# A change to a kernel

A Trainium2 kernel in raw Bass. Each change is traced through the code before it is run; then its result is given, and at the end why.

## The inputs

From the reference program:

~~~python
D_MODEL = 1024
BATCH = 1
SEQ = 128
DEPTH = 2
DEC_BATCH = 1
DEC_SEQ = 512
PAST_LEN = 128
GRID_W = 64
ROPE_BASE = 10000.0
NORM_EPS = 1e-6
NEG_INF = -1e30
QBLOCK = 128
N_BRANCH = 4
BRANCH_W = 256
RET_H = 4
RET_DK = 64
RET_DV = 64
RET_CHUNK = 128
WIN_HQ = 4
WIN_HKV = 2
WIN_HD = 64
WINDOW = 128
WIN_BLOCK = 128
DIFF_H = 4
DIFF_D = 32
DIFF_DV = 2 * DIFF_D
MLA_H = 4
MLA_NOPE = 64
MLA_ROPE = 32
MLA_V = 64
MLA_QRANK = 256
MLA_KVRANK = 128
D_FF = 2816
CONV_W = 3
IN_SPLITS = (RET_H * RET_DK, RET_H * RET_DK, RET_H * RET_DV, RET_H * RET_DV, WIN_HQ * WIN_HD, WIN_HKV * WIN_HD, WIN_HKV * WIN_HD, DIFF_H * 2 * DIFF_D, DIFF_H * 2 * DIFF_D, DIFF_H * DIFF_DV, MLA_QRANK, MLA_KVRANK, MLA_ROPE)
IN_WIDTH = sum(IN_SPLITS)
kernel_name = 'hybrid_diffusion_step'
~~~

The reference program's inputs, by name, type and shape:

~~~text
x_prompt: float32 [1, 128, 1024]
x_sample: float32 [1, 512, 1024]
state_ret: float32 [1, 2, 2, 4, 64, 64]
cache_win_k: float32 [1, 2, 128, 2, 64]
cache_win_v: float32 [1, 2, 128, 2, 64]
cache_diff_k: float32 [1, 2, 128, 4, 64]
cache_diff_v: float32 [1, 2, 128, 4, 64]
cache_mla_ckv: float32 [1, 2, 128, 128]
cache_mla_krope: float32 [1, 2, 128, 32]
c: float32 [1, 1024]
c_ctx: float32 [1024]
w_mod: float32 [2, 1024, 6144]
b_mod: float32 [2, 6144]
g_mix: float32 [2, 1024]
w_in: float32 [2, 1024, 2720]
ret_decay: float32 [2, 2, 4]
win_sink: float32 [2, 4]
diff_lambda: float32 [2, 4, 32]
g_diff: float32 [2, 64]
g_mla_q: float32 [2, 256]
w_mla_uq: float32 [2, 256, 384]
g_mla_kv: float32 [2, 128]
w_mla_ukv: float32 [2, 128, 512]
w_branch: float32 [2, 4, 256, 1024]
w_gate: float32 [2, 1024, 4096]
b_gate: float32 [2, 4096]
w_out: float32 [2, 1024, 1024]
g_ffn: float32 [2, 1024]
w_up: float32 [2, 1024, 5632]
b_up: float32 [2, 5632]
w_conv: float32 [2, 3, 5632]
b_conv: float32 [2, 5632]
w_down: float32 [2, 2816, 1024]
g_final: float32 [1024]
~~~

## The kernel

This version passes the check below. Parts that the changes do not touch are left out, as marked.

~~~python
import math
from contextlib import ExitStack
import numpy as np
import concourse.bass as bass
from concourse import mybir
F32 = mybir.dt.float32
F32R = mybir.dt.float32r
ACT = mybir.ActivationFunctionType
ALU = mybir.AluOpType
AX = mybir.AxisListType
P = 128
D = 1024
KD = D // P
# ... lines 14 to 17 left out
T = TOK // P
NL = LAT // P
HALF = TOK // 2
PAST = 128
KEYS = TOK + PAST
# ... lines 23 to 26 left out
FFT = D_FF // P
BW = 256
# ... lines 29 to 31 left out
BANK = 512
PADDED = TOK + 2
# ... lines 34 to 55 left out
    at, where = 0, {}
# ... lines 57 to 88 left out
MOD_ORDER = [i for p in range(4) for i in (p, p + 4)] + list(range(8, 24))
PAIR_AT = {(g, dh, kh): 4 * g + 2 * dh + kh for g in range(2) for dh in range(2) for kh in range(2)}
def weight_units(li):
    mod = iter(MOD_ORDER[8 if li else 0:])
# ... lines 93 to 103 left out
    for kind, i in MLP:
        units.append((kind, i, True, li))
        if kind == "down" and i in PAIR_AT and li + 1 < DEPTH:
            units.append(("mod", MOD_ORDER[PAIR_AT[i]], False, li + 1))
    return units
ROW_BANK = ((0, 1, 2, 3, 4), (0, 1, 5, 6, 7))
TURN_BANK = {"in": ((2, 3), (1, 4), (3, 5), (6, 7), (4, 5)), "ffn": ((2, 3), (0, 1), (4, 5), (2, 3), (6, 7))}
SWEEPS = ((0, (0, 1, 2)), (1, (0, 1, 2)), (0, (3, 4)), (1, (3, 4)))
TURN_BASE = {(0, "in"): 0, (0, "ffn"): KD, (1, "in"): KD + T, (1, "ffn"): KD + 2 * T}
# ... lines 113 to 115 left out
WHOLE = ((0, 0, CTX), (1, CTX, TOK))
LAYER_UNITS = [weight_units(li) for li in range(DEPTH)]
UNITS = [unit for layer in LAYER_UNITS for unit in layer]
# ... lines 119 to 124 stand in the diff
LOW_BY_VECTOR = [("in", (0, 0)), ("in", (0, 1))]
def part_slots():
    slots, n = [], 0
    for key in SPLIT_KEYS:
        if key == ("up", 0):
            slots.append(WS)
        else:
            slots.append(n % WS)
# ... lines 133 to 136 left out
def part_slot(li, s):
    return WS if SLOT[s] == WS else (SLOT[s] + li * FLIP) % WS
def split_at(li, s):
    return UNIT_AT[(li,) + SPLIT_KEYS[s]]
# ... lines 141 to 147 stand in the diff
for a, (br, t, h) in enumerate(HEADS):
    MAPS += [(a, c) for c in range(2 if br == 2 else 1)]
FIRST_MAP = [next(m for m, (b, _) in enumerate(MAPS) if b == a) for a in range(len(HEADS))]
N_MAPS, N_HEADS = len(MAPS), len(HEADS)
EARLY = 10
def fill_order(br):
    n, at = br - 1, (8, 14, 18)[br - 1]
    gate = lambda c: ("gate", 16 * n + c)
    branch = lambda c: ("branch", 16 * n + c)
    mod, row = (lambda k: ("mod", at + k)), (lambda k: ("mod_row", at + k))
    if br == 1:
        return [[gate(10)], [branch(0), gate(11)], [branch(1)], [branch(2), mod(0)], [row(0), branch(3)], [gate(12)],
                [branch(4), mod(1)], [branch(5), row(1)], [branch(6), mod(2)], [branch(7), row(2)], [branch(8), gate(13)], [branch(9), mod(3)],
                [row(3)], [branch(10)], [branch(11), mod(4)], [branch(12), row(4)], [], [branch(13), mod(5)], [row(5)], [],
# ... lines 162 to 184 left out
    return next(i for i, step in enumerate(FILL[br]) if ("gate", 16 * (br - 1) + 4 * mp + 3) in step)
# ... lines 186 to 200 left out
def build(nc, a, outs):
    (y_prompt, y_sample, o_state, o_win_k, o_win_v, o_diff_k, o_diff_v, o_ckv, o_krope) = outs
    where, n_const = const_at()
    ctx = ExitStack()
    with ctx:
        slab = nc.alloc_sbuf_tensor("slab", [P, (nc.sbuf_usable_end - 1344) // 4], F32)
        top = [1536]
        def at(name, shape, dtype=F32, offset=None):
            size = int(np.prod(shape[1:])) * 4
            if offset is None:
                offset = top[0]
                top[0] += (size + 31) // 32 * 32
            assert offset + size <= nc.sbuf_usable_end - 64, (name, offset + size)
            return nc.alloc_sbuf_tensor_at(name, shape, dtype, offset=offset)
# ... lines 215 to 218 left out
        raw = [at(f"raw{i}", [P, 2048]) for i in range(RAW)]
        w_hi = [at(f"w_hi{i}", [P, 2048], F32R) for i in range(WS)]
        w_lo = [at(f"w_lo{i}", [P, 2048], F32R) for i in range(WS)]
        const = at("const", [P, n_const])
        ones = at("ones", [P, P])
        vcol = at("vcol", [P, 317])
        mcol = at("mcol", [P, 64])
        cond = at("cond", [P, 16])
        cond_c = at("cond_c", [P, KD, 34])
        mod = at("mod", [P, 48, 2])
# ... lines 229 to 244 left out
        st5 = at("st5", [P, 4, 20])
        stat = at("stat", [P, 7, 8])
        eps_c = at("eps_c", [P, 1])
        token = at("token", [P, 1])
        BASE = (top[0] + 31) // 32 * 32
# ... lines 250 to 285 left out
        w_br = at("w_br", [P, 2, D], offset=OTR + 5120)
# ... lines 287 to 291 left out
        mix_hi = at("mix_hi", [P, KD, TOK], F32R, offset=BASE)
        mix_lo = at("mix_lo", [P, KD, TOK], F32R, offset=BASE + 20480)
# ... lines 294 to 299 stand in the diff
        gate_rows = nc.dram_tensor("gate_rows", [DEPTH, 2, 2, D], F32).ap()
        t1 = at("t1", [P, 2, TOK], offset=NT + 5120)
        xn0 = at("xn0", [P, T, D], offset=BASE + 20480)
        xn = at("xn", [P, 2, D], offset=BASE + 57344)
        hn = at("hn", [P, 2, D], offset=BASE + 65536)
        part_out = at("part_out", [P, 2, BANK], offset=BASE + 73728)
        part_down = at("part_down", [P, 2, BANK], offset=BASE + 51392)
        grow = at("grow", [P, 2, D], offset=BASE + 77984)
        mod_turned = at("mod_turned", [P, 4, 32], offset=BASE + 86208)
        gate_row = at("gate_row", [P, BANK], offset=BASE + 85504)
        a_hi = at("a_hi", [P, ACT_SLOTS, PADDED], F32R, offset=BASE)
        a_lo = at("a_lo", [P, ACT_SLOTS, PADDED], F32R, offset=BASE + 25696)
        FB = BASE + 57344
        u_pad = at("u_pad", [P, 2, 2, UB], offset=FB)
        conv = at("conv", [P, 2, PADDED], offset=FB + 10304)
        usig = at("usig", [P, PADDED], offset=FB + 15456)
# ... lines 316 to 322 stand in the diff
        ident = c("ident")
        ps = ctx.enter_context(nc.psum_tensor("ps", [P, 8 * BANK], F32))
# ... lines 325 to 328 left out
        def mod_col(i):
            return FILL_BANK[("mod", i)] * BANK
# ... lines 331 to 343 left out
            return ap.rearrange("p (a n) -> p a n", a=2)
        BMOD, GMIX, GFFN, BGATE, BUP, BCONV, GDIFF, WCONV = 0, 48, 56, 64, 96, 140, 184, (185, 229, 273)
# ... lines 346 to 357 stand in the diff
        ahead_done = Signal("modulation_ahead", 4)
        mvec_t, mvec_done = Signal("mod_vectors_transposed"), Signal("mod_vectors_ready")
        mod_done, scl_done = Signal("mod_ready", 20), Signal("scale_ready", 5)
        squared, rms_done, rstd_done, xn_done = Signal("row_squares"), Signal("row_rms"), Signal("row_rstd"), Signal("row_normed")
# ... lines 362 to 457 left out
        TAIL = 6 * BANK + 256
# ... lines 459 to 509 left out
        def raw_released(u):
            kind, i, split, li = UNITS[u]
            if split:
                return low_ready(li, SPLIT_KEYS.index((kind, i)))
            if kind == "mod":
                return [(mod_mm, counts(li)(mod_mm, MOD_ORDER.index(i) + 1))]
            return [(mla_mm, counts(li)(mla_mm, {"uq": 5 + T, "ukv": 7 + T + 4 + T + 1}[kind]))]
# ... lines 517 to 545 left out
        def _(sp):
            def load_small(li):
                one = slice(li, li + 1)
                loads = [0]
                def load(dst, src):
                    loads[0] += 1
                    sp.dma_start(dst, src).then_inc(small.sem, 16)
# ... lines 553 to 560 left out
                load(cache[:, 768:896], a["cache_mla_ckv"][0, one].rearrange("l p d -> p (l d)"))
                load(cache[:, 896:928], a["cache_mla_krope"][0, one].rearrange("l p d -> p (l d)"))
                for r in range(2):
# ... lines 564 to 595 stand in the diff
                sp.wait_ge(y_done.sem, t + 1)
                dst = y_prompt.rearrange("b p d -> p b d") if t == 0 else y_sample[:, (t - 1) * P:t * P, :].rearrange("b p d -> p b d")
                sp.dma_start(dst, y_tm[:, t:t + 1, :]).then_inc(y_out.sem, 16)
            sp.wait_ge(y_out.sem, 16 * T)
        @block.gpsimd
        def _(pool):
            for li in range(DEPTH):
                now = counts(li)
                for s in range(2 if li == 0 else 0, N_SPLIT):
                    u = split_at(li, s)
                    n = unit_cols(u) // 2 if s == 0 else unit_cols(u)
# ... lines 607 to 613 stand in the diff
            mm, tr = nc.tensor.matmul, nc.tensor.transpose
            pe.wait_ge(const_in.sem, 48)
            tr(bank(7, 0, 16), crow[:, :], ident[0:16, 0:16]).then_inc(cond_t.sem, 1)
            def turn_vectors(b):
# ... lines 618 to 634 stand in the diff
                        pe.wait_ge(sig.sem, count)
                    _, k, n = unit_shape[split_at(layer, s)]
                    return [w[part_slot(layer, s)][:, 0:k * n].rearrange("p (k n) -> p k n", k=k) for w in (w_hi, w_lo)]
                def product3(outs2, w_hl, w_at, x_hl, x_at, first, final):
                    for q, (wi, xi) in enumerate(((0, 0), (0, 1), (1, 0))):
                        for out, at_ in zip(outs2, x_at):
                            ins = mm(out, w_at(w_hl[wi]), at_(x_hl[xi]), start=first and q == 0, stop=final and q == 2)
                    return ins
                def mod_unit(i):
                    w = raw_unit("mod", i)
# ... lines 645 to 664 left out
                def mod_ahead(n, g):
                    if n % 4 < 2:
                        pe.wait_ge(up_done.sem, now(up_done, min(FFT, sum(UP_GROUPS[g]) + AHEAD)))
                    else:
                        pe.wait_ge(down_read.sem, now(down_read, 2 * T * g + T))
                    if n % 2:
                        sig, count = ahead_read(li + 1, n - 1)
                        pe.wait_ge(sig.sem, count)
                    mod_rows(li + 1, MOD_ORDER[n], ahead_col(n))
                def mod_transpose(i):
                    pe.wait_ge(row_done.sem, now(row_done, i - 7))
                    pe.wait_ge(mod_done.sem, now(mod_done, i - 4))
                    for m in range(2):
                        c0 = mod_t_col(i) + 2 * m
# ... lines 679 to 690 stand in the diff
                    pe.wait_ge(xn_done.sem, ROW_BASE[layer, which] + t + 1)
                    if t >= 2:
                        pe.wait_ge(t1_done.sem, TURN_BASE[layer, which] + t - 1)
                        pe.wait_ge(t1_act.sem, ROW_BASE[layer, which] - T + t - 1)
                    if which == "in" and t == 3:
                        pe.wait_ge(x_down.sem, counts(layer - 1)(x_down, n_down))
                    if which == "ffn" and t == 4:
                        pe.wait_ge(x_out.sem, counts(layer)(x_out, 2 * T))
                    for k in range(KD):
# ... lines 700 to 795 left out
                def attention(br):
                    head0 = 4 * T * (br - 1)
                    for i in range(STEPS):
# ... lines 799 to 809 left out
                        if i < 4 * T and br == 2:
                            a_ = head0 + i
                            _, t, h = HEADS[a_]
# ... lines 813 to 820 left out
                        if i < 4 * T and br == 3:
                            a_ = head0 + i
                            _, t, h = HEADS[a_]
# ... lines 824 to 828 left out
                        if LAG + 1 <= i <= 4 * T + LAG and (i - LAG) % 2 == 0:
                            a_ = head0 + i - LAG - 2
                            _, t, h = HEADS[a_]
# ... lines 832 to 854 left out
                                last = tr(at_, prob(m)[:, j * P:(j + 1) * P], ident)
                            last.then_inc(pt_mm.sem, 1)
                        for item in filling(br, i)[1:]:
# ... lines 858 to 863 stand in the diff
                        turn_channels(k + 2)
                        if k in (0, 1, 3):
                            mod_pair((1, 2, None, 3)[k])
                    behind = {(k, 4): lambda k=k: behind_channel(k) for k in range(KD - 2)}
                    in_product(0, behind=behind)
                else:
                    def turn_rest():
                        pe.wait_ge(t1_done.sem, TURN_BASE[li, "in"] + 4)
                        turn_vectors(7)
# ... lines 873 to 878 stand in the diff
                    pe.wait_ge(z_done.sem, now(z_done, t + 1))
                    if t >= 2:
# ... lines 881 to 1133 left out
                def down_sweep(g, dh, kh, tiles, ks=None):
# ... lines 1135 to 1139 left out
                    for t in tiles:
# ... lines 1141 to 1145 left out
                        if kh == 0 and dh == 1 and t >= 3 and (g, 0, 1) in PAIR_AT and li + 1 < DEPTH:
                            sig, count = ahead_read(li + 1, PAIR_AT[g, 0, 1])
# ... lines 1148 to 1164 left out
                def turn_mod_vectors():
                    pe.wait_ge(rows_in.sem, counts(li + 1)(rows_in, 16 * N_ROWS))
                    tr(bank(7, 0, 64), rows[0:64, 0, :], ident[0:64, 0:64]).then_inc(mvec_t.sem, 1)
                def down_tiles(g, dh, kh):
# ... lines 1169 to 1177 left out
                    if (g, dh, kh) in PAIR_AT and li + 1 < DEPTH:
                        if (g, dh, kh) == (0, 0, 0):
                            pe.wait_ge(up_done.sem, now(up_done, sum(UP_GROUPS[g]) + AHEAD))
# ... lines 1181 to 1191 left out
        def _(sc):
            act_ = nc.scalar.activation
            load_rows(sc, 0)
            sc.wait_ge(cond_raw.sem, 1)
# ... lines 1196 to 1208 stand in the diff
                nxt = [0]
                def round_unit():
                    s = nxt[0]
# ... lines 1212 to 1235 stand in the diff
                def take_row(i):
                    sc.wait_ge(mod_mm.sem, now(mod_mm, i + 1))
                    if i > 9:
                        sc.wait_ge(mod_t.sem, now(mod_t, i - 9))
                    act_(mod_row[:, i % 2, :], ps[:, mod_col(i):mod_col(i) + 256], ACT.Copy).then_inc(row_done.sem, 1)
                def row_rms(which, t, junk):
# ... lines 1242 to 1250 left out
                    act_(junk, x[:, t, :], ACT.Square, accum_out=st5[:, 2, t:t + 1]).then_inc(squared.sem, 1)
                    sc.wait_ge(squared.sem, n)
                    act_(st5[:, 0, t:t + 1], st5[:, 2, t:t + 1], ACT.Sqrt, bias=eps_c[:], scale=1.0 / D).then_inc(rms_done.sem, 1)
                def row_scaled(which, t):
                    sc.wait_ge(rstd_done.sem, ROW_BASE[li, which] + t + 1)
                    act_(xn[:, t % 2, :], x[:, t, :], ACT.Identity, scale=st5[:, 1, t:t + 1]).then_inc(xn_done.sem, 1)
                def root_table():
                    act_(stat[:, 6, 0:1], eps_c[:], ACT.Sqrt)
                def row_modulated(which, t):
                    sc.wait_ge(turn_mm.sem, TURN_BASE[li, which] + t + 1)
                    i, w = (0, 1)[which == "ffn"], min(t, 1)
                    for k in range(KD // 2):
                        src = bank(TURN_BANK[which][t][k // 4], k % 4 * P, k % 4 * P + P)
                        ins = act_(hn[:, t % 2, k * P:(k + 1) * P], src, ACT.Identity, scale=scl[:, i, k, w:w + 1], bias=mod[:, 24 * i + k, w:w + 1])
# ... lines 1265 to 1328 left out
                def take_gate(q):
# ... lines 1330 to 1333 left out
                    dst = gs[:, q % 4, :] if n else acc[:, m, half * HALF:(half + 1) * HALF]
                    act_(dst, bank(FILL_BANK[("gate", q)], 0, HALF), ACT.Tanh, bias=vcol[:, BGATE + 8 * n + m:BGATE + 8 * n + m + 1], scale=0.5)\
                        .then_inc(g_out.sem, 1)
                def attention(br):
                    head0 = 4 * T * (br - 1)
                    for i in range(STEPS):
                        if i >= LAG + 4 and (i - LAG) % 4 == 0:
                            take_heads(br, (i - LAG) // 4 - 1)
                        if i < 4 * T:
                            a_ = head0 + i
                            _, t, h = HEADS[a_]
                            nk = P * len(key_blocks(br, t))
                            for m2 in range(2 if br == 2 else 1):
# ... lines 1347 to 1350 left out
                                bias = stat[:, 1, m % 8:m % 8 + 1]
                                if br == 1:
                                    act_(stat[:, 3, m % 8:m % 8 + 1], sink[:, h:h + 1], ACT.Exp, bias=bias)
                                act_(prob(m)[:, 0:nk], bank(score_bank(m), 0, nk), ACT.Exp, bias=bias, scale=SCALES[br],
                                     accum_out=stat[:, 2, m % 8:m % 8 + 1]).then_inc(exp_done.sem, 1)
                        if LAG <= i < 4 * T + LAG:
# ... lines 1357 to 1367 left out
                            ins = act_(turned(a_).rearrange("p b q -> p (b q)")[:, 0:min(nk, BANK)], bank(pt_bank(br, a_), 0, min(nk, BANK)), ACT.Copy)
                            if nk > BANK:
                                ins = act_(turned(a_)[:, 4, :], ps[:, TAIL:TAIL + P], ACT.Copy)
                            ins.then_inc(pt_done.sem, 1)
# ... lines 1372 to 1383 left out
                act_(dec_t[:, 1, :], dec_t[:, 0, :], ACT.Exp, scale=-1.0)
                act_(dsum[:, 2:4], dsum[:, 0:2], ACT.Exp).then_inc(tab_exp.sem, 1)
                if li:
                    round_unit()
# ... lines 1388 to 1393 stand in the diff
                        act_(decay_f[:, 2 * odd + j, :], c("dpos"), ACT.Exp, scale=lgam[:, h:h + 1])
                        act_(decay_b[:, 2 * odd + j, :], c("dneg"), ACT.Exp, scale=lgam[:, 4 + h:5 + h])
                for r in range(2):
                    for j in range(2):
                        act_(qdec[:, 2 * r + j, :], c("rowb" if r else "rowf"), ACT.Exp, scale=lgam[:, 8 + 2 * r + j:9 + 2 * r + j])
                    act_(kdec[:, r, :], lgam[:, 4 * r:4 * r + 4], ACT.Exp, scale=c("colb" if r else "colf"))
                act_(cdec[:], lgam[:, 8:12], ACT.Exp, scale=float(P)).then_inc(tab_exp.sem, 1)
# ... lines 1401 to 1418 left out
                for t in range(T):
# ... lines 1420 to 1423 left out
                    src = bank(4 + t % 2, 0, BW).rearrange("p (k n) -> p k n", k=2)
# ... lines 1425 to 1436 left out
                for r in range(3):
                    sc.wait_ge(qk_mm.sem, now(qk_mm, r + 1))
                    if r == 2:
                        for half_ in range(2):
                            for g in range(2):
                                ins = act_(wk_t[64 * half_:64 * half_ + 64, g, :], ps[64 * g:64 * g + 64, 2 * BANK:2 * BANK + KEYS], ACT.Copy)
# ... lines 1443 to 1555 left out
                for kind, j in MLP:
                    if kind == "up":
# ... lines 1558 to 1561 left out
                        for part in range(2):
                            bias = vcol[:, BUP + FFT * part + j:BUP + FFT * part + j + 1]
                            u = u_pad[:, j % 2, part, :]
                            edge, b0, b1 = (CUT, s4 + part, s4 + part + 2) if j < 2 else (HALF, s4 + 2 * part, s4 + 2 * part + 1)
                            for d0, b, c0, n in ((1, b0, 0, CTX), (2 + CTX, b0, CTX, edge - CTX), (2 + edge, b1, 0, TOK - edge)):
                                ins = act_(u[:, d0:d0 + n], bank(b, c0, c0 + n), ACT.Identity, bias=bias)
# ... lines 1568 to 1570 left out
                    if kind == "up":
# ... lines 1572 to 1579 left out
                        act_(a_hi[:, j % ACT_SLOTS, :], act[:], ACT.Copy).then_inc(ah_done.sem, 1)
# ... lines 1581 to 1587 left out
        def _(ve):
            V = nc.vector
            tt, ts, stt = V.tensor_tensor, V.tensor_scalar, V.scalar_tensor_tensor
            V.memset(ones[:], 1.0).then_inc(made.sem, 1)
            V.memset(eps_c[:], EPS).then_inc(made.sem, 1)
            V.memset(lam_init[:], LAM0).then_inc(made.sem, 1)
            V.memset(cond_c[:], 0.0).then_inc(made.sem, 1)
            ve.wait_ge(made.sem, 4)
            ve.wait_ge(cond_t.sem, 1)
            V.tensor_copy(cond[:], bank(7, 0, 16)).then_inc(cond_raw.sem, 1)
            ve.wait_ge(cond_sig.sem, 1)
            ve.wait_ge(cond_raw.sem, 1)
            tt(cond[:], cond[:], stat[:, 0:2, :].rearrange("p a b -> p (a b)"), ALU.mult).then_inc(cond_done.sem, 1)
            ve.wait_ge(cond_done.sem, 1)
            cond_k = cond[:].rearrange("p (w k) -> p k w", w=2)
            V.tensor_copy(cond_c[:, :, 2:4], cond_k).then_inc(cond_done.sem, 1)
            step = Steps()
            def take_vectors(li):
                ve.wait_ge(vec_t.sem, counts(li)(vec_t, 1))
                V.tensor_copy(vcol[:], bank(7 if li else 6, 0, 317)).then_inc(vec_done.sem, 1)
# ... lines 1608 to 1623 stand in the diff
                    ve.wait_ge(mod_t.sem, now(mod_t, i - 7))
                    c0 = mod_t_col(i)
                    tt(mod[:, 2 * i:2 * i + 2, :], ps[:, c0:c0 + 4].rearrange("p (m w) -> p m w", m=2),
                       vcol[:, BMOD + 2 * i:BMOD + 2 * i + 2].unsqueeze(2).to_broadcast([P, 2, 2]), ALU.add).then_inc(mod_done.sem, 1)
                def take_ahead(n):
                    ve.wait_ge(mvec_done.sem, li + 2)
                    ve.wait_ge(mod_mm.sem, counts(li + 1)(mod_mm, n + 1))
                    c0, i, half = ahead_col(n), MOD_ORDER[n], slice(2 * (n % 2), 2 * (n % 2) + 2)
                    V.transpose(mod_turned[:, half, :].rearrange("p b r -> p (b r)"), ps[:, c0:c0 + 64]).then_inc(vstep.sem, 1)
                    ve.wait_ge(vstep.sem, step())
                    sig, count = ahead_read(li + 1, n)
                    tt(mod[:, 2 * i:2 * i + 2, :], mod_turned[:, half, 0:2],
                       mcol[:, 2 * i:2 * i + 2].unsqueeze(2).to_broadcast([P, 2, 2]), ALU.add).then_inc(sig.sem, 1)
                    if n % 2:
                        ve.wait_ge(ahead_done.sem, n // 2 + 1)
                        ve.wait_ge(sig.sem, count)
                        scale(0, 2 * (n // 2), 2)
                def take_pair(p):
                    ve.wait_ge(mvec_done.sem, 1)
                    ve.wait_ge(mod_mm.sem, now(mod_mm, 2 * p + 2))
                    c0 = pair_col(p)
                    V.transpose(mod_turned[:].rearrange("p b r -> p (b r)"), ps[:, c0:c0 + P]).then_inc(vstep.sem, 1)
                    ve.wait_ge(vstep.sem, step())
                    for second in range(2):
                        i = p + 4 * second
                        ins = tt(mod[:, 2 * i:2 * i + 2, :], mod_turned[:, 2 * second:2 * second + 2, 0:2],
                                 mcol[:, 2 * i:2 * i + 2].unsqueeze(2).to_broadcast([P, 2, 2]), ALU.add)
                    ins.then_inc(mod_done.sem, 1)
                    ve.wait_ge(mod_done.sem, now(mod_done, p + 1))
                    scale(0, 2 * p, 2)
                def scale(i, k0, n):
# ... lines 1655 to 1657 left out
                def channel_modulated(k):
                    ve.wait_ge(turn_mm.sem, k + 1)
                    for w, c0, c1 in WHOLE:
                        ins = ts(t1[:, k % 2, c0:c1], bank(5, c0, c1), scl[:, 0, k, w:w + 1], mod[:, k, w:w + 1], ALU.mult, ALU.add)
                    ins.then_inc(t1_done.sem, 1)
                def channel_low(k):
                    ve.wait_ge(hh_done.sem, k + 1)
                    tt(h_lo[:, k, :], t1[:, k % 2, :], h_hi[:, k, :].bitcast(F32), ALU.subtract).then_inc(h_done.sem, 1)
                def row_modulated(layer, which, t):
                    ve.wait_ge(turn_mm.sem, TURN_BASE[layer, which] + t + 1)
                    i, w = (0, 1)[which == "ffn"], min(t, 1)
                    for k in range(KD // 2, KD):
                        src = bank(TURN_BANK[which][t][k // 4], k % 4 * P, k % 4 * P + P)
                        ins = ts(hn[:, t % 2, k * P:(k + 1) * P], src, scl[:, i, k, w:w + 1], mod[:, 24 * i + k, w:w + 1], ALU.mult, ALU.add)
                    ins.then_inc(t1_done.sem, 1)
                def row_low(layer, which, t):
                    ve.wait_ge(hh_done.sem, TURN_BASE[layer, which] + t + 1)
                    tt(h_lo[:, :, row_cols(t)], hn[:, t % 2, :].rearrange("p (k n) -> p k n", k=KD), h_hi[:, :, row_cols(t)].bitcast(F32), ALU.subtract)\
                        .then_inc(h_done.sem, 1)
                def norm_rows(layer, which, add, between):
# ... lines 1678 to 1689 left out
                    row_low(layer, which, 1)
                    row_modulated(layer, which, 2)
                    rstd(3)
                    add(4)
                    row_low(layer, which, 2)
                    rstd(4)
                    row_modulated(layer, which, 3)
                    row_low(layer, which, 3)
                    row_modulated(layer, which, 4)
                    row_low(layer, which, 4)
                def low_weights(key, c0, c1, layer):
# ... lines 1701 to 1726 stand in the diff
                    cosv = cos.rearrange("p (t c) -> p t c", t=NL)
                    sinv = sin.rearrange("p (t c) -> p t c", t=NL)
                    for t in range(NL):
                        ready(t + 1)
                        for i in range(4):
                            lo, other = i * w, (i ^ 1) * w
                            ins = tt(tmp[:, t, :, lo:lo + w], zv[:, t, :, other:other + w],
                                     sinv[:, t, lo:lo + w].unsqueeze(1).to_broadcast([P, n, w]), ALU.mult)
                        ins.then_inc(vstep.sem, 1)
                        ve.wait_ge(vstep.sem, step())
                        tt(zv[:, t], zv[:, t], cosv[:, t].unsqueeze(1).to_broadcast([P, n, 4 * w]), ALU.mult).then_inc(vstep.sem, 1)
                        ve.wait_ge(vstep.sem, step())
                        ins = tt(zv[:, t], zv[:, t], tmp[:, t], ALU.add)
                    return ins
                def take_branch(q):
# ... lines 1742 to 1747 left out
                    else:
                        part = gprod[:, half * HALF:(half + 1) * HALF]
                        stt(part, gs[:, q % 4, :], 1.0, bank(FILL_BANK[("branch", q)], 0, HALF), ALU.add, ALU.mult).then_inc(b_read.sem, 1)
# ... lines 1751 to 1753 left out
                        tt(to, to, part, ALU.add).then_inc(acc_sum.sem, 1)
                def attention(br):
                    head0 = 4 * T * (br - 1)
                    def softmax_bias(a_, m2):
                        _, t, h = HEADS[a_]
# ... lines 1759 to 1762 left out
                        if br == 1:
                            masked = [(j, mk) for j, (_, mk) in enumerate(window_blocks(t)) if mk]
                            for j, mk in masked:
                                ins = tt(bank(b, j * P, j * P + P), bank(b, j * P, j * P + P), c(mk), ALU.add)
# ... lines 1767 to 1778 left out
                    def probs_normed(a_):
# ... lines 1780 to 1785 left out
                        if br == 1:
                            tt(stat[:, 5, c0:c0 + 1], den, stat[:, 3, c0:c0 + 1], ALU.add).then_inc(vstep.sem, 1)
                            ve.wait_ge(vstep.sem, step())
                            den = stat[:, 5, c0:c0 + 1]
                        V.reciprocal(rec, den).then_inc(vstep.sem, 1)
                        ve.wait_ge(vstep.sem, step())
                        p = prob(m)[:, 0:nk]
                        if br == 2:
                            p2 = prob(m + 1)[:, 0:nk]
                            ts(p2, p2, stat[:, 4, c0 + 1:c0 + 2], lam[:], ALU.mult, ALU.mult).then_inc(vstep.sem, 1)
                            ve.wait_ge(vstep.sem, step())
                            stt(p, p, stat[:, 4, c0:c0 + 1], p2, ALU.mult, ALU.add).then_inc(norm_done.sem, 1)
                        else:
                            ts(p, p, rec, None, ALU.mult).then_inc(norm_done.sem, 1)
# ... lines 1800 to 1812 left out
                if li:
                    take_vectors(li)
# ... lines 1815 to 1820 stand in the diff
                    ve.wait_ge(vstep.sem, step())
                stt(dec_t[:, 0, :], decay[:], -1.0, decay[:], ALU.mult, ALU.max)
                dl = dlam[:].rearrange("p (a b) n -> p a b n", b=2)
                tt(dprod[:], dl[:, :, 0, :], dl[:, :, 1, :], ALU.mult).then_inc(vstep.sem, 1)
                ve.wait_ge(vstep.sem, step())
                V.tensor_reduce(dsum[:, 0:2], dprod[:], AX.X, ALU.add).then_inc(tab_arg.sem, 1)
                ve.wait_ge(tab_exp.sem, now(tab_exp, 1))
                zc, s_, s2, q_ = (dec_t[:, i_, :] for i_ in (1, 2, 3, 0))
                ts(s2, zc, 2.0, None, ALU.add).then_inc(vstep.sem, 1)
                ve.wait_ge(vstep.sem, step())
                V.reciprocal(q_, s2).then_inc(vstep.sem, 1)
                ve.wait_ge(vstep.sem, step())
                tt(s_, zc, q_, ALU.mult).then_inc(vstep.sem, 1)
                ve.wait_ge(vstep.sem, step())
                tt(s2, s_, s_, ALU.mult).then_inc(vstep.sem, 1)
                ve.wait_ge(vstep.sem, step())
                ts(q_, s2, 1.0 / 19, None, ALU.mult).then_inc(vstep.sem, 1)
# ... lines 1838 to 1843 left out
                ts(s_, decay[:], 0.0, None, ALU.min).then_inc(vstep.sem, 1)
# ... lines 1845 to 1848 left out
                tt(lam[:], lam[:], lam_init[:], ALU.subtract).then_inc(vstep.sem, 1)
# ... lines 1850 to 2080 left out
~~~

## The check

Each version is built for the chip and then run in the instruction-level simulator with its race detector on. The run must end, and the outputs must be finite and agree with the reference within bounds. A version can fail by a data race, a semaphore race, a deadlock, NaN or inf, wrong values, a read of memory that it has not written, or a refusal by the build. The simulator fills memory that was never written with NaN and refuses most reads of bytes that still belong to an earlier tile.

## Change 1, to the kernel above

~~~diff
--- before.py
+++ after.py
@@ -119,6 +119,17 @@
 UNIT_AT = {(li, kind, i): u for u, (kind, i, _, li) in enumerate(UNITS)}
 RAW = 3
 WS = 2
+EARLY_HOME = {("mod", 1): RAW, ("mod", 5): RAW + 1, ("mod", 3): RAW + 2, ("mod", 7): RAW + 3}
+def unit_homes():
+    homes, ring = [], 0
+    for kind, i, _, li in UNITS:
+        if li == 0 and (kind, i) in EARLY_HOME:
+            homes.append(EARLY_HOME[kind, i])
+        else:
+            homes.append(ring % RAW)
+            ring += 1
+    return homes
+HOME = unit_homes()
 SPLIT_KEYS = [(kind, i) for kind, i, split, _ in LAYER_UNITS[0] if split]
 assert SPLIT_KEYS == [(kind, i) for kind, i, split, _ in LAYER_UNITS[1] if split]
 N_SPLIT = len(SPLIT_KEYS)
@@ -141,7 +152,9 @@
 def unit_loads(u):
     return 2 if UNITS[u][0] == "up" else 1
 def loaded_count(u):
-    return 16 * sum(unit_loads(v) for v in range(u % RAW, u + 1, RAW))
+    return 16 * sum(unit_loads(v) for v in range(u + 1) if HOME[v] == HOME[u])
+def unit_before(u):
+    return next((v for v in range(u - 1, -1, -1) if HOME[v] == HOME[u]), None)
 HEADS = [(br, t, h) for br in (1, 2, 3) for t in range(T) for h in range(4)]
 PROBS = {1: 4, 2: 6, 3: 4}
 MAPS = []
@@ -294,6 +307,7 @@
         sig = at("sig", [P, 2, TOK], offset=BASE + 57344)
         w_hi.append(at("w_hi_up", [P, 2048], F32R, offset=BASE + 40960))
         w_lo.append(at("w_lo_up", [P, 2048], F32R, offset=BASE + 49152))
+        raw += [at(f"raw_early{i}", [P, 2048], offset=BASE + o) for i, o in enumerate((40960, 49152, 0, 8192))]
         o3_hi, o3_lo = at("o3_hi", [P, 2, TOK], F32R, offset=OTR), at("o3_lo", [P, 2, TOK], F32R, offset=OR)
         w3_hi, w3_lo = at("w3_hi", [P, 2, D], F32R, offset=BASE + 49152), at("w3_lo", [P, 2, D], F32R, offset=OTR + 5120)
         x_saved = nc.dram_tensor("x_saved", [P, T, D], F32).ap()
@@ -316,7 +330,7 @@
         act = at("act", [P, PADDED], offset=FB + 18048)
         y_tm = at("y_tm", [P, T, D], offset=BASE + 57344)
         g_fin = at("g_fin", [P, D], offset=H_HI)
-        crow = at("crow", [16, P], offset=BASE + 49152)
+        crow = at("crow", [16, P], offset=BASE + 16384)
         def c(name, lo=0, hi=None):
             s, n = where[name]
             return const[:, s + lo:s + (n if hi is None else hi)]
@@ -346,12 +360,13 @@
         class Signal:
             def __init__(self, name, per_layer=1):
                 self.sem, self.per = ctx.enter_context(nc.semaphore(name)), per_layer
-        raw_loaded = [Signal(f"raw_loaded{i}") for i in range(RAW)]
+        raw_loaded = [Signal(f"raw_loaded{i}") for i in range(RAW + len(EARLY_HOME))]
         hi_done, lo_done, lo_vec = Signal("w_high_ready", N_SPLIT), Signal("w_low_ready"), Signal("w_low_by_vector")
         half_mm = Signal("in_first_half", 6)
         N_ROWS, N_SMALL = 10, 15
         rows_in, small = Signal("rows_loaded", 16 * N_ROWS), Signal("small_loaded", 16 * N_SMALL)
-        start_loaded, const_in, made = Signal("start_loaded"), Signal("const_loaded"), Signal("constants_made")
+        start_loaded = [Signal(f"start_loaded{t}") for t in range(T)]
+        const_in, tables_in, made = Signal("const_loaded"), Signal("tables_loaded"), Signal("constants_made")
         cond_t, cond_raw, cond_sig, cond_done = (Signal(n) for n in ("cond_t", "cond_raw", "cond_sigmoid", "cond_ready"))
         vec_t, vec_done = Signal("vectors_transposed"), Signal("vectors_ready")
         mod_mm, (row_done, mod_t) = Signal("mod_product", 24), (Signal(n, 16) for n in ("mod_row_ready", "mod_transposed"))
@@ -564,32 +579,37 @@
                     for j in range(2):
                         load(state0[:, r, j, :], a["state_ret"][0, one, r, 2 * j:2 * j + 2].rearrange("l e d v -> (l e d) v"))
                 assert loads[0] == N_SMALL, loads
-            sp.dma_start(const[:], a["const"]).then_inc(const_in.sem, 16)
+            sp.dma_start(const[:, 0:P], a["const"][:, 0:P]).then_inc(const_in.sem, 16)
             sp.dma_start(crow[0:8, :], a["c_ctx"].rearrange("(k p) -> k p", p=P)).then_inc(const_in.sem, 16)
             sp.dma_start(crow[8:16, :], a["c"].rearrange("b (k p) -> (b k) p", p=P)).then_inc(const_in.sem, 16)
-            sp.dma_start(x[:, 0:1, :], a["x_prompt"].rearrange("b p d -> p b d")).then_inc(start_loaded.sem, 16)
-            sp.dma_start(x[:, 1:T, :], a["x_sample"].rearrange("b (t p) d -> p (b t) d", p=P)).then_inc(start_loaded.sem, 16)
+            def load_start():
+                sp.dma_start(x[:, 0:1, :], a["x_prompt"].rearrange("b p d -> p b d")).then_inc(start_loaded[0].sem, 16)
+                for t in range(1, T):
+                    sp.dma_start(x[:, t:t + 1, :], a["x_sample"][:, (t - 1) * P:t * P, :].rearrange("b p d -> p b d")).then_inc(start_loaded[t].sem, 16)
             for li in range(DEPTH):
                 now = counts(li)
                 one = slice(li, li + 1)
                 for kind, i, _, wl in LAYER_UNITS[li]:
                     u = UNIT_AT[wl, kind, i]
+                    if li == 0 and (kind, i) == ("in", (0, 0)):
+                        load_start()
                     if li == 0 and (kind, i) == ("in", (1, 0)):
                         load_small(0)
+                        sp.dma_start(const[:, P:n_const], a["const"][:, P:n_const]).then_inc(tables_in.sem, 16)
                     if li + 1 < DEPTH and (kind, i) == ("up", 8):
                         sp.wait_ge(up_mm.sem, now(up_mm, 2))
                         load_rows(sp, li + 1)
                         load_small(li + 1)
                     src, k, n = unit_source(kind, i, wl)
-                    dst = raw[u % RAW][:, 0:k * n].rearrange("p (k n) -> p k n", k=k)
-                    if u >= RAW:
-                        for sig, count in raw_released(u - RAW):
+                    dst = raw[HOME[u]][:, 0:k * n].rearrange("p (k n) -> p k n", k=k)
+                    if unit_before(u) is not None:
+                        for sig, count in raw_released(unit_before(u)):
                             sp.wait_ge(sig.sem, count)
                     for part in range(unit_loads(u)):
                         if kind == "up":
-                            sp.dma_start(dst[:, :, part * P:(part + 1) * P], src[:, :, part]).then_inc(raw_loaded[u % RAW].sem, 16)
+                            sp.dma_start(dst[:, :, part * P:(part + 1) * P], src[:, :, part]).then_inc(raw_loaded[HOME[u]].sem, 16)
                         else:
-                            sp.dma_start(dst, src).then_inc(raw_loaded[u % RAW].sem, 16)
+                            sp.dma_start(dst, src).then_inc(raw_loaded[HOME[u]].sem, 16)
             sp.wait_ge(up_mm.sem, DEPTH * up_mm.per)
             sp.dma_start(g_fin[:], a["g_final"].unsqueeze(0).to_broadcast([P, D])).then_inc(gfin.sem, 16)
             for t in range(T):
@@ -607,7 +627,7 @@
                     pool.wait_ge(hi_done.sem, now(hi_done, s + 1))
                     for c0 in range(0, n, 512):
                         c1 = min(n, c0 + 512)
-                        ins = nc.gpsimd.tensor_tensor(w_lo[part_slot(li, s)][:, c0:c1], raw[u % RAW][:, c0:c1], w_hi[part_slot(li, s)][:, c0:c1].bitcast(F32), ALU.subtract)
+                        ins = nc.gpsimd.tensor_tensor(w_lo[part_slot(li, s)][:, c0:c1], raw[HOME[u]][:, c0:c1], w_hi[part_slot(li, s)][:, c0:c1].bitcast(F32), ALU.subtract)
                     ins.then_inc(lo_done.sem, 1)
         @block.tensor
         def _(pe):
@@ -618,17 +638,15 @@
                 for s, (n, c0) in enumerate(((96, 0), (89, 96), (88, 185), (44, 273))):
                     last = tr(bank(b, c0, c0 + n), rows[0:n, s, :], ident[0:n, 0:n])
                 last.then_inc(vec_t.sem, 1)
-            pe.wait_ge(rows_in.sem, 16 * N_ROWS)
-            turn_vectors(6)
             pe.wait_ge(cond_done.sem, 2)
             pe.wait_ge(made.sem, 4)
             for li in range(DEPTH):
                 now = counts(li)
                 def raw_unit(kind, i=0, layer=li):
                     u = UNIT_AT[layer, kind, i]
-                    pe.wait_ge(raw_loaded[u % RAW].sem, loaded_count(u))
+                    pe.wait_ge(raw_loaded[HOME[u]].sem, loaded_count(u))
                     _, k, n = unit_shape[u]
-                    return raw[u % RAW][:, 0:k * n].rearrange("p (k n) -> p k n", k=k)
+                    return raw[HOME[u]][:, 0:k * n].rearrange("p (k n) -> p k n", k=k)
                 def split_unit(kind, i, layer=li):
                     s = SPLIT_KEYS.index((kind, i))
                     for sig, count in low_ready(layer, s):
@@ -679,12 +697,13 @@
                         last = mm(ps[:, c0:c0 + 2], mod_row[:, i % 2, m * P:(m + 1) * P], c("fold", 0, 2), start=True, stop=True)
                     last.then_inc(mod_t.sem, 1)
                 def turn_channels(k):
-                    pe.wait_ge(xn_done.sem, T)
                     if k == 0:
                         pe.wait_ge(vec_done.sem, 1)
                     if k:
                         pe.wait_ge(t1_done.sem, k)
                     for t in range(T):
+                        if k == 0:
+                            pe.wait_ge(xn_done.sem, t + 1)
                         last = tr(bank(5, t * P, t * P + P), xn0[:, t, k * P:(k + 1) * P], ident)
                     last.then_inc(turn_mm.sem, 1)
                 def turn_rows(layer, which, t):
@@ -858,6 +877,8 @@
                             fill(item)
                 if li == 0:
                     mod_pair(0)
+                    pe.wait_ge(rows_in.sem, 16 * N_ROWS)
+                    turn_vectors(6)
                     turn_channels(0)
                     turn_channels(1)
                     def behind_channel(k):
@@ -873,6 +894,8 @@
                     first_product({(0, 2): lambda: turn_rows(li, "in", 3), (1, 0): lambda: turn_rows(li, "in", 4), (1, 1): turn_rest})
                     pe.wait_ge(vec_done.sem, now(vec_done, 1))
                 in_product(1)
+                if li == 0:
+                    pe.wait_ge(tables_in.sem, 16)
                 pe.wait_ge(z_done.sem, now(z_done, T + 3))
                 fill(("gate", 0))
                 for t in range(T):
@@ -1196,13 +1219,11 @@
             act_(stat[:, 0:2, :].rearrange("p a b -> p (a b)"), cond[:], ACT.Sigmoid).then_inc(cond_sig.sem, 1)
             sc.wait_ge(made.sem, 4)
             act_(stat[:, 6, 0:1], eps_c[:], ACT.Sqrt)
-            sc.wait_ge(start_loaded.sem, 32)
-            for t in range(T + 1):
-                if t < T:
-                    act_(xn0[:, t, :], x[:, t, :], ACT.Square, accum_out=st5[:, 2, t:t + 1]).then_inc(squared.sem, 1)
-                if t:
-                    sc.wait_ge(squared.sem, t)
-                    act_(st5[:, 0, t - 1:t], st5[:, 2, t - 1:t], ACT.Sqrt, bias=eps_c[:], scale=1.0 / D).then_inc(rms_done.sem, 1)
+            for t in range(T):
+                sc.wait_ge(start_loaded[t].sem, 16)
+                act_(xn0[:, t, :], x[:, t, :], ACT.Square, accum_out=st5[:, 2, t:t + 1]).then_inc(squared.sem, 1)
+                sc.wait_ge(squared.sem, t + 1)
+                act_(st5[:, 0, t:t + 1], st5[:, 2, t:t + 1], ACT.Sqrt, bias=eps_c[:], scale=1.0 / D).then_inc(rms_done.sem, 1)
             for li in range(DEPTH):
                 now = counts(li)
                 one = slice(li, li + 1)
@@ -1212,24 +1233,24 @@
                     nxt[0] += 1
                     u = split_at(li, s)
                     n = unit_cols(u)
-                    sc.wait_ge(raw_loaded[u % RAW].sem, loaded_count(u))
+                    sc.wait_ge(raw_loaded[HOME[u]].sem, loaded_count(u))
                     if slot_before(s) is not None:
                         sig, count = parts_released(slot_before(s))
                         sc.wait_ge(sig.sem, now(sig, count))
                     elif li:
                         sig, count = parts_released(max(q for q in range(N_SPLIT) if part_slot(li - 1, q) == part_slot(li, s)))
                         sc.wait_ge(sig.sem, counts(li - 1)(sig, count))
-                    act_(w_hi[part_slot(li, s)][:, 0:n], raw[u % RAW][:, 0:n], ACT.Copy).then_inc(hi_done.sem, 1)
+                    act_(w_hi[part_slot(li, s)][:, 0:n], raw[HOME[u]][:, 0:n], ACT.Copy).then_inc(hi_done.sem, 1)
                 def round_quarter(q):
                     s = nxt[0]
                     u = split_at(li, s)
                     n = unit_cols(u) // 4
                     if q == 0:
-                        sc.wait_ge(raw_loaded[u % RAW].sem, loaded_count(u))
+                        sc.wait_ge(raw_loaded[HOME[u]].sem, loaded_count(u))
                         if slot_before(s) is not None:
                             sig, count = parts_released(slot_before(s))
                             sc.wait_ge(sig.sem, now(sig, count))
-                    ins = act_(w_hi[part_slot(li, s)][:, q * n:(q + 1) * n], raw[u % RAW][:, q * n:(q + 1) * n], ACT.Copy)
+                    ins = act_(w_hi[part_slot(li, s)][:, q * n:(q + 1) * n], raw[HOME[u]][:, q * n:(q + 1) * n], ACT.Copy)
                     if q == 3:
                         ins.then_inc(hi_done.sem, 1)
                         nxt[0] += 1
@@ -1388,6 +1409,7 @@
                 take_z(0)
                 round_unit()
                 sc.wait_ge(tab_arg.sem, now(tab_arg, 2))
+                sc.wait_ge(tables_in.sem, 16)
                 for odd in range(2):
                     for j in range(2):
                         h = 2 * j + odd
@@ -1608,16 +1630,9 @@
                 ve.wait_ge(vec_done.sem, counts(li)(vec_done, 1))
                 ts(vcol[:, BGATE:BGATE + 32], vcol[:, BGATE:BGATE + 32], 0.5, None, ALU.mult).then_inc(vstep.sem, 1)
                 ve.wait_ge(vstep.sem, step())
-            take_vectors(0)
-            V.tensor_copy(mcol[:], vcol[:, 0:64]).then_inc(mvec_done.sem, 1)
             def row_rstd(n, t):
                 ve.wait_ge(rms_done.sem, n)
                 V.reciprocal(st5[:, 1, t:t + 1], st5[:, 0, t:t + 1]).then_inc(rstd_done.sem, 1)
-            ve.wait_ge(start_loaded.sem, 32)
-            for t in range(T):
-                row_rstd(t + 1, t)
-                ve.wait_ge(rstd_done.sem, t + 1)
-                ts(xn0[:, t, :], x[:, t, :], st5[:, 1, t:t + 1], None, ALU.mult).then_inc(xn_done.sem, 1)
             for li in range(DEPTH):
                 now = counts(li)
                 def take_mod(i):
@@ -1701,26 +1716,32 @@
                     s = SPLIT_KEYS.index(key)
                     u = split_at(layer, s)
                     ve.wait_ge(hi_done.sem, counts(layer)(hi_done, s + 1))
-                    tt(w_lo[part_slot(layer, s)][:, c0:c1], raw[u % RAW][:, c0:c1], w_hi[part_slot(layer, s)][:, c0:c1].bitcast(F32), ALU.subtract)\
+                    tt(w_lo[part_slot(layer, s)][:, c0:c1], raw[HOME[u]][:, c0:c1], w_hi[part_slot(layer, s)][:, c0:c1].bitcast(F32), ALU.subtract)\
                         .then_inc(lo_vec.sem, 1)
                 def mixer_norm():
-                    take_pair(0)
+                    for t in range(T):
+                        if t == 3:
+                            take_vectors(0)
+                            V.tensor_copy(mcol[:], vcol[:, 0:64]).then_inc(mvec_done.sem, 1)
+                        if t == 4:
+                            take_pair(0)
+                        row_rstd(t + 1, t)
+                        ve.wait_ge(start_loaded[t].sem, 16)
+                        ve.wait_ge(rstd_done.sem, t + 1)
+                        ts(xn0[:, t, :], x[:, t, :], st5[:, 1, t:t + 1], None, ALU.mult).then_inc(xn_done.sem, 1)
                     ve.wait_ge(scl_done.sem, 1)
                     channel_modulated(0)
                     low_weights(("in", (0, 0)), 0, 512, 0)
+                    channel_low(0)
                     channel_modulated(1)
-                    channel_low(0)
                     low_weights(("in", (0, 0)), 512, 2048, 0)
                     for k in range(2, KD + 1):
-                        if k % 2:
-                            channel_modulated(k)
-                            channel_low(k - 1)
-                        else:
-                            channel_low(k - 1)
-                            if k < KD:
+                        channel_low(k - 1)
+                        if k < KD:
+                            if k % 2 == 0:
                                 take_pair(k // 2)
                                 ve.wait_ge(scl_done.sem, k // 2 + 1)
-                                channel_modulated(k)
+                            channel_modulated(k)
                         if k == 4:
                             low_weights(("in", (0, 1)), 0, 2048, 0)
                 def rope(zv, n, w, cos, sin, tmp, ready):
@@ -1815,6 +1836,7 @@
                 else:
                     mixer_norm()
                 ve.wait_ge(small.sem, now(small, 16 * N_SMALL))
+                ve.wait_ge(tables_in.sem, 16)
                 for odd in range(2):
                     half_ = slice(64 * odd, 64 * odd + 64)
                     V.tensor_copy(decay[half_, 8:12], decay[half_, 0:8].rearrange("p (c e) -> p e c", e=2)[:, odd]).then_inc(vstep.sem, 1)
~~~

### Trace

**Step 1, the hunks.**
- Top: `EARLY_HOME` and `HOME` send layer 0's `mod` units 1, 5, 3, 7 to raw[3] to raw[6]. The rest keep a ring of three.
- `loaded_count` and `unit_before` now go by home.
- `raw_early0..3` lie at BASE+40960, 49152, 0 and 8192. `crow` moves to BASE+16384.
- Signals: seven `raw_loaded`, five `start_loaded[t]`, and a new `tables_in`.
- SP: `const` is split at column P. The `x` loads move to just before unit ("in",(0,0)), and the rest of `const` goes behind `load_small(0)`.
- GpSimd, PE, ACT and VectorE: `u % RAW` becomes `HOME[u]`.
- PE: `turn_vectors(6)` (bank 6) moves behind `mod_pair(0)`. `turn_channels(0)` waits per tile, and a `tables_in` wait is added.
- ACT: the row squares wait per tile, and a `tables_in` wait is added.
- VectorE: `take_vectors(0)` and the row scaling move into `mixer_norm`, whose channel order changes. A `tables_in` wait is added.

**Step 2, do the new raw buffers overlap live bytes?** Each is 2048*4 = 8192 bytes, so they cover 0..16384 and 40960..57344 from BASE. `xn0` is 5*1024*4 = 20480 bytes at 20480..40960. `crow` is 512 bytes at 16384..16896. All are disjoint, and `sig` starts at 57344.

`rows` and the small tables have hidden addresses. Layer 1's `load_rows` and `load_small` are issued at ("up", 8) while `a_hi`, `a_lo` and `part_down` occupy 0 to about 55488 in the passing kernel. That argues against those targets lying in most of this range, though not in the last 1856 bytes. `t1` at `NT+5120` and `h_hi` at `H_HI` have bases that are left out, so their distance from the new buffers cannot be confirmed.

**Step 3, later owners of those bytes.** `w_hi_up` and `w_lo_up` belong to ("up",0); they, `mix_hi` and `a_hi` all come after the early loads. `mod_pair(3)` is issued in `behind[(3,4)]`, inside `in_product(0)`. Any result of that product comes from later PE work, and the Trainium skill's TensorE page says matmuls complete in program order. Consumers of the product therefore follow the reads of raw[3..6].

**Step 4, homes and counts.** The order of mod units is 0, 4, 1, 5, 2, 6, 3, 7. Among mod units alone, homes run 0, 1, 3, 4, 2, 0, 5, 6; interleaving with "in" units is in omitted lines and shifts only the ring entries. `loaded_count(u)` sums the loads of all v up to u with the same home, giving 16 for each early unit. `unit_before` gives the previous unit of the same home, so a reload waits for that unit's readers. An early home has no predecessor and is never reused, since layer 1's mod units fail `li == 0`. A two-load "up" unit still counts 32.

**Step 5, can SP block before `load_start()`?** Units before ("in",(0,0)) can wait only on a ring predecessor. For a reload of home 0 behind mod 0, the wait would be `mod_mm` >= 1. PE issues `mod_pair(0)` after `cond_done` and `made`, before any wait on `rows_in` or `xn_done`. It supplies `mod_mm` 1 and 2 without `x`, so SP reaches the loads. A hidden wait inside `mod_pair` cannot be read.

**Step 6, start-up on ACT and VectorE.** For t=0, ACT waits `start_loaded[0]` 16, squares, waits `squared` 1, takes the root and sets `rms_done` 1. VectorE waits `rms_done` 1, takes the reciprocal, waits `start_loaded[0]` and `rstd_done` 1, and overwrites `xn0[:,0]`. ACT's junk write there precedes `rms_done`, so the write is ordered. Each tile has its own DMA semaphore, so the skill's DMA-page warning about two DMAs sharing one semaphore does not apply.

At t=3 VectorE waits for `vec_t`. PE has issued `turn_vectors(6)` after `rows_in` and before its first `xn_done` wait. At t=4 `take_pair(0)` needs `mvec_done` 1 and `mod_mm` 2, both available. The last trip waits `rms_done` 5 and gives `xn_done` 5. No circle forms.

**Step 7, PSUM.** `turn_channels(0)` fills bank 5 for t=0..3 and the first 128 columns of bank 6 for t=4. Bank 6 holds the vectors until `take_vectors(0)` copies them. PE waits `vec_done` 1 before the whole loop, which closes that collision. Does t=4 meet the read in `take_pair(0)`? It needs `xn_done` 5, issued after that read and `rstd_done` waits. `pair_col` is hidden, so a conflict of tiles 0 to 3 with that read cannot be excluded from the page. The old order also allowed `take_pair(0)` beside those bank 5 transposes, which is context and no proof.

**Step 8, the new channel order.** VectorE now runs mod 0, low 0, mod 1, low 1, pair 1, mod 2, low 2, mod 3, low 3, pair 2, mod 4.

First trip: `channel_low(0)` needs ACT's `hh_done` 1, which needs `t1_done` 1. Mod 1 needs `turn_mm` 2, and PE's `turn_channels(1)` waits only `t1_done` 1.

For k=2, pair 1 needs PE's `behind_channel(0)`. That follows PE's channel 0 work, which can use low 0 and the first 512 columns already produced.

Middle, k=4: low 3 precedes pair 2, whose units are multiplied in `behind_channel(1)`. Mod 4 needs `turn_mm` 5 from `behind_channel(2)`, where PE needs at most low 2 and `t1_done` 4. Both come earlier on VectorE. ("in",(0,1)) lows follow mod 4, and only the second half of the channels needs them.

Last: k=6 needs `mod_pair(3)` from `behind_channel(3)`, after low 3 and mod 4. Mod 7 needs `behind_channel(5)`, after low 5, and k=8 only runs low 7. ACT's interleaving of rounding is omitted; `t1_done` is never held back for an `hh_done` beyond the preceding channel.

**Step 9, the two `t1` slots.** Mod 2 overwrites slot 0, last read by ACT for `hh_done` 1 and by low 0. VectorE has waited `hh_done` 2 in low 1, which ACT gives only after its wait for `t1_done` 2; mod 1 carries that increment and comes after low 0 on VectorE, so the wait covers low 0's read too. Mod 7 against mod 5 is the same with `hh_done` 7 already waited.

**Step 10, the split of `const`.** Early PE transposes use `ident` and need it in columns 0..P; `const_at` is hidden. Its width is P columns, and the dedicated first load suggests that placement. Shown table users wait: ACT before `c("dpos")`, VectorE before the decay work and after `mixer_norm`, PE before `fill(("gate", 0))`. SP issues the second load before any release wait for ("in",(1,0)). Earlier releases come from mod products and `low_weights` in `mixer_norm`, none behind `tables_in`.

**Step 11, moved vector copy.** `take_vectors(0)` waits `vec_done` before scaling, and `mcol` copies columns 0..64 while the scaling touches 64..96. `take_pair` waits `mvec_done` before reading `mcol`. Calls to `step()` follow the emitted order.

**Step 12, forecast.** No fault appears in the printed lines. The riskiest new access is the unguarded DMA into `raw_early` storage. Its overlay with `xn0` and `crow` is closed by `offset=BASE + 16384` and the byte ranges, and its later reuse by PE order. What remains is the hidden `NT` and `H_HI` bases and the place of `ident`. A pass is the likelier outcome; a race over those bytes would be the next candidate.

Verdict before the run: it passes the check (chance of passing: 77 in 100).

### Result

The version passed the check. It also gave the right result on a Trainium2 chip.

## Why change 1 passed

A near version failed with a data race:

~~~text
RaceCondition: Single-core race (core 0)
WRITE(raw_early1_142) without proper synchronization with prior op READ(crow_166) which is PE instruction #1, but this WRITE is only synchronized with PE instructions through #0. The current op is SDMA packets on HWDGE queue of SP (qSPDynamicHW) engines 0,1,2,3,4,5,6,7,8,9,10,11,12,13,14,15 (#12 on engine 0).
Prior Instruction I-1276 :  PE Matmult wait:S[const_loaded]>=48 out=[dt.float32@ps_set+3584:[[4096, 128], [1, 16]]] in=[dt.float32@const_60_set:[[1928, 16], [1, 16]], dt.float32@crow_166_set:[[128, 16], [1, 128]]] start_tensor_calc=True stop_tensor_calc=True is_transpose=True tile_size=(32, 128) tile_position=(0, 0)  update:S[cond_t]++1
[cut]
~~~

From that version to this one:

~~~diff
--- before.py
+++ after.py
@@ -331,5 +331,5 @@
         y_tm = at("y_tm", [P, T, D], offset=BASE + 57344)
         g_fin = at("g_fin", [P, D], offset=H_HI)
-        crow = at("crow", [16, P], offset=BASE + 49152)
+        crow = at("crow", [16, P], offset=BASE + 16384)
         def c(name, lo=0, hi=None):
             s, n = where[name]
~~~

The riskiest new accesses are the four early weight loads. `unit_before(u)` is `None` for their homes, so SP issues those DMAs with no release wait, and their targets must hold nothing still being read.

The first bytes read on PE are `crow`: `tr(bank(7, 0, 16), crow[:, :], ident[0:16, 0:16])` waits only for `const_in` 48. In the near version `crow` sat at `BASE + 49152`, which is also the offset of `raw_early1`, the home of ("mod", 5). The message names that pair: the SDMA write to `raw_early1` is ordered with PE only through #0, while the `crow` read is PE #1. SP never waits for `cond_t`, so the load may overwrite `crow` before the transpose reads it.

`offset=BASE + 16384` removes the overlap. `crow` spans 16384..16896 from BASE. `raw_early2` and `raw_early3` together fill 0..16384, `xn0` begins at 20480, and the other two early buffers fill 40960..57344.

The deciding rule comes from the code and the message: a load with no wait needs storage whose earlier readers it cannot meet. Before the change 49152 was safe for `crow` against these loads, because every unit then went to one of the three ring buffers. The chip run gave the right result for this version; the near version has no chip run shown.

The trace in hindsight. Step 2 decided it, by showing that the early buffers, `crow` and `xn0` are disjoint; step 12 then named the unguarded load as the riskiest access and quoted the `crow` offset. Step 5's use of `mod_mm` 1 and step 8's claim that only the second half needs the ("in",(0,1)) lows rest on left-out lines; so do step 2's doubts about `NT` and `H_HI`, `pair_col` in step 7 and the place of `ident` in step 10. The near message prints the identity operand as `const_60_set` with no offset, which fits a start at column 0. The pass shows that the checker found no fault from any of these.

To carry over. When weight loads gain buffers laid over existing storage with no release wait, list every earlier reader of those bytes, even a one-time start-up transpose, and confirm that it is disjoint or ordered before the DMA.
